# A change to a kernel

A Trainium2 kernel in Tile. Each change is traced through the code before it is run; then its result is given, and at the end why.

## The inputs

From the reference program:

~~~python
D_MODEL = 1024
BATCH = 1
SEQ = 256
DEPTH = 2
HEAD_DIM = 64
ROPE_THETA = 10000.0
SWA_HEADS = 16
SWA_KV_HEADS = 4
SWA_WINDOW = 128
SWA_BLOCK = 128
SWA_Q = SWA_HEADS * HEAD_DIM
SWA_KV = SWA_KV_HEADS * HEAD_DIM
SWA_IN = SWA_Q + 2 * SWA_KV
NSA_HEADS = 16
NSA_KV_HEADS = 4
CMP_LEN = 32
CMP_STRIDE = 16
CMP_HIDDEN = 256
SEL_BLOCK = 64
SEL_TOPN = 16
NSA_WINDOW = 512
NSA_QCHUNK = 32
SEL_FORCE = 1e4
NSA_Q = NSA_HEADS * HEAD_DIM
NSA_KV = NSA_KV_HEADS * HEAD_DIM
NSA_IN = NSA_Q + 6 * NSA_KV + 3 * NSA_HEADS
D_FF = 3584
N_EXPERTS = 8
TOP_K = 2
DN_ALPHA = (2 * DEPTH) ** 0.25
DN_BETA = (8 * DEPTH) ** -0.25
LN_EPS = 1e-5
NEG_INF = -1e30
N_EVEN = (DEPTH + 1) // 2
N_ODD = DEPTH // 2
kernel_name = 'hybrid_swa_sink_nsa_moe_deepnorm'
~~~

The reference program's inputs, by name, type and shape:

~~~text
x: float32 [1, 256, 1024]
a_w_in: float32 [1, 1024, 1536]
a_w_out: float32 [1, 1024, 1024]
a_sinks: float32 [1, 16]
b_w_in: float32 [1, 1024, 2608]
b_w_out: float32 [1, 1024, 1024]
b_cmp_pos_k: float32 [1, 32, 64]
b_cmp_pos_v: float32 [1, 32, 64]
b_cmp_k_w1: float32 [1, 2048, 256]
b_cmp_k_w2: float32 [1, 256, 64]
b_cmp_v_w1: float32 [1, 2048, 256]
b_cmp_v_w2: float32 [1, 256, 64]
ffn_w_gate: float32 [1, 1024, 3584]
ffn_w_up: float32 [1, 1024, 3584]
ffn_w_down: float32 [1, 3584, 1024]
moe_router: float32 [1, 1024, 8]
moe_w_gate: float32 [1, 8, 1024, 3584]
moe_w_up: float32 [1, 8, 1024, 3584]
moe_w_down: float32 [1, 8, 3584, 1024]
ln_gain: float32 [2, 2, 1024]
ln_bias: float32 [2, 2, 1024]
~~~

## The kernel

This version passes the check below. Parts that the changes do not touch are left out, as marked.

~~~python
from contextlib import ExitStack
import numpy as np
import concourse.bass as bass
import concourse.tile as tile
from concourse import mybir
from concourse._compat import with_exitstack
F32 = mybir.dt.float32
F32R = mybir.dt.float32r
BF16 = mybir.dt.bfloat16
I32 = mybir.dt.int32
AF = mybir.ActivationFunctionType
OP = mybir.AluOpType
AX = mybir.AxisListType
P = 128
S = 256
NT = S // P
D = 1024
KT = D // P
HD = 64
NH = 16
NKV = 4
G = NH // NKV
# ... lines 23 to 25 left out
NE = 8
CMP_LEN = 32
CMP_STRIDE = 16
NCMP = (S - CMP_LEN) // CMP_STRIDE + 1
CP = 16
CMP_HID = 256
SWA_IN = 1536
NSA_IN = 2608
SCALE = HD ** -0.5
ALPHA = 4 ** 0.25
# ... lines 36 to 43 stand in the diff
    inv = f32(1.0) / (f32(10000.0) ** (np.arange(0, HD, 2, dtype=f32) / f32(HD)))
# ... lines 45 to 57 stand in the diff
    c = np.arange(CP)[None, :]
    seen = ((CMP_STRIDE * c + CMP_LEN - 1 <= np.arange(S)[:, None]) & (c < NCMP)) * 1.0
    cmp_mask = np.stack([np.where(seen > 0, 0.0, NEG), seen], 1)
    fl = np.concatenate([eye, np.broadcast_to(j, (P, P)), np.broadcast_to(np.arange(NE)[None, :], (P, NE)),
                         np.full((P, 1), -0.5), (i // CP == np.arange(8)[None, :]) * 1.0], 1)
    return {"rope": rope.astype(f32), "cbf": bf.astype(bf16), "cf": fl.astype(f32),
            "cmask": cmp_mask.astype(f32)}
@with_exitstack
def trunk(ctx: ExitStack, tc: tile.TileContext, a, out, dbg=None):
    nc = tc.nc
    dbg = dbg or {}
    PE, ACT, DVE, POOL, SP = nc.tensor, nc.scalar, nc.vector, nc.gpsimd, nc.sync
    const = ctx.enter_context(tc.tile_pool(name="const", bufs=1))
    act = ctx.enter_context(tc.tile_pool(name="act", bufs=1))
    wts = ctx.enter_context(tc.tile_pool(name="wts", bufs=1))
# ... lines 73 to 127 stand in the diff
        PE.matmul(ps, xh, wl, start=False, stop=False)
        PE.matmul(ps, xl, wh, start=False, stop=last)
    def gemm(ps, T, part, k0, kt, cols=slice(None)):
        wh, wl = part
        for k in range(wh.shape[1]):
            mm3(ps, (T[0][:, k0 + k, :], T[1][:, k0 + k, :]), (wh[:, k, cols], wl[:, k, cols]),
                k0 + k == 0, k0 + k == kt - 1)
    def new_T():
        return tuple(act.tile([P, KT, P], F32R, name=n, tag=n, bufs=2) for n in ("Th", "Tl"))
    def transposed(src):
        T = new_T()
        for h in range(2):
            ps = bank().rearrange("p (k t) -> p k t", k=4)
            for k in range(4):
                PE.transpose(ps[:, k, :], src[:, (4 * h + k) * P:(4 * h + k + 1) * P], ident)
            split(T[0][:, 4 * h:4 * h + 4, :], T[1][:, 4 * h:4 * h + 4, :], ps)
        return T
    class Lazy(dict):
        def __init__(self, make):
            super().__init__()
            self.make = make
# ... lines 149 to 174 stand in the diff
            gens = [g for g in gens if next(g, gens) is not gens]
    def together_gen(*gens):
        gens = list(gens)
        while gens:
            gens = [g for g in gens if next(g, gens) is not gens]
            yield
    def run(*gens):
        for g in gens:
            yield from g
    class Norm:
        def __init__(self, xs, i, j):
            self.xs = xs
            self.at = i, j
            self.pre = [act.tile([P, D], F32, name="x", tag="x", bufs=4) for _ in range(NT)]
            self.st = [act.tile([P, 2, 6], F32, name="st", bufs=2) for _ in range(NT)]
        def load(self, gain, bias):
            i, j = self.at
            self.gain, self.bias = gain, bias
# ... lines 193 to 199 stand in the diff
            s = slice(h * 512, (h + 1) * 512)
            DVE.scalar_tensor_tensor(self.pre[t][:, s], self.xs[t][:, s], ALPHA, ps, op0=OP.mult, op1=OP.add)
            self.stats(t, h)
        def stats(self, t, h):
            DVE.bn_stats(self.st[t][:, h, :], self.pre[t][:, h * 512:(h + 1) * 512])
        def apply(self, t):
            mv = act.tile([P, 4], F32, name="mv", bufs=2)
            DVE.bn_aggr(mv[:, 0:2], self.st[t])
            DVE.tensor_scalar_add(mv[:, 2:3], mv[:, 1:2], EPS)
            POOL.tensor_tensor(mv[:, 3:4], mv[:, 2:3], mhalf, op=OP.pow)
            for h in range(2):
                s = slice(h * 512, (h + 1) * 512)
# ... lines 212 to 234 stand in the diff
        DVE.tensor_tensor(A, A, B, op=OP.add)
        return A
    def four_T(src):
        pb = bank().rearrange("p (k t) -> p k t", k=4)
# ... lines 239 to 251 stand in the diff
        k = rotate(pool, ps, t, NKV)
        kd = pool.tile([P, 2, NKV, 2, HD], F32R, name="kd", tag="p", bufs=PB)
# ... lines 254 to 273 stand in the diff
        def add(j):
# ... lines 275 to 281 stand in the diff
                    j == 0, j == KT - 1)
# ... lines 283 to 297 stand in the diff
    def plan_swiglu(w):
        back = None
        for wg, wu, wd in w:
            for c in range(NFC):
                f = slice(c * FC, (c + 1) * FC)
                plan(wg[:, f])
                plan(wu[:, f])
                if back is not None:
                    plan(back)
                back = wd[f, :]
# ... lines 308 to 316 left out
    plan(w1s[1], False)
    plan(wb[:, KW + 280:KW + 560])
    plan(w1s[2], False)
    plan(w1s[3], False)
    for c in (0, 512):
        plan(wb[:, c:c + 512])
    for h in range(2):
        plan(wo[:, h * 512:(h + 1) * 512])
# ... lines 325 to 330 stand in the diff
    SP.dma_start(nsink[:, 0, :], a["a_sinks"].to_broadcast([P, NH]))
    DVE.tensor_scalar_mul(nsink[:, 1, :], nsink[:, 0, :], -1.0)
    with tc.tile_pool(name="swa", bufs=1) as pool:
        PT, PB = 6, 6
        kT = pool.tile([P, 2, NKV, S], F32R, name="kT")
        v = pool.tile([P, NT, NKV, HD], F32, name="v")
        qT = [pool.tile([P, NH, P], F32R, name=f"qT{t}") for t in range(NT)]
        def keys_values(ps, t):
            ps = ps.rearrange("p (h d) -> p h d", d=HD)
            ts = slice(t * P, (t + 1) * P)
            ACT.activation(v[:, t], ps[:, NKV:, :], AF.Copy)
            yield from keys(pool, kT[:, 0, :, ts], kT[:, 1, :, ts], ps[:, :NKV, :], t)
# ... lines 343 to 350 stand in the diff
                      skip_group_check=True)
            for i in range(2):
# ... lines 353 to 366 stand in the diff
                DVE.tensor_scalar(p[:, i, :], p[:, i, :], mx[:, 5, i:i + 1], None, op0=OP.mult)
            yield
            pb = bank()[:, :2 * nk]
            for k in range(t + 1):
                for i in range(2):
# ... lines 372 to 378 stand in the diff
                for i in range(2):
                    n = 2 * k + i
                    PE.matmul(po[i * HD:(i + 1) * HD, :P], v[:, k, g, :], pt[:, n * P:(n + 1) * P],
# ... lines 382 to 396 stand in the diff
            if whole:
                parts = take(2)
                for t in range(n):
                    for i, part in enumerate(parts):
                        gemm(ps[t], Ts[t], part, i * KT // 2, KT)
            else:
                for i in range(2):
                    part, = take()
                    for t in range(n):
                        gemm(ps[t], Ts[t], part, i * KT // 2, KT)
        def down(c, hTs, ys, last, between=None):
            def add(t, i, part):
                for k in range(2):
                    for o in range(2):
                        mm3(ys[t][o], (hTs[t][0][:, 2 * i + k, :], hTs[t][1][:, 2 * i + k, :]),
                            (part[0][:, k, o * 512:(o + 1) * 512], part[1][:, k, o * 512:(o + 1) * 512]),
                            c == 0 and i + k == 0, c == NFC - 1 and i + k == 2)
            if last is None:
                for i in range(2):
                    part, = take()
                    for t in range(n):
                        add(t, i, part)
                    if i == 0 and between:
                        between()
            else:
                if between:
                    between()
                parts = take(2)
# ... lines 425 to 432 stand in the diff
            for c in range(NFC):
                gs = [bank() for _ in range(n)]
                gate_up(gs, Ts, c == 0)
                hs = []
                for t in range(n):
# ... lines 438 to 457 left out
                if ys is None:
                    ys = [[bank() for _ in range(2)] for _ in range(n)]
                follow(c)
                back = (lambda between=None, c=c, hTs=hTs, ys=ys, last=last:
                        down(c, hTs, ys, last if c == NFC - 1 else None, between))
# ... lines 463 to 481 stand in the diff
            ACT.dma_start(posn[:, k, :], a[pos][0].rearrange("(k s) d -> k (s d)", s=2))
        wk2 = pool.tile([P, 2, 2, HD], F32, name="wk2")
        wv2 = pool.tile([P, 2, HD], F32, name="wv2")
        for e in range(2):
            ACT.dma_start(wk2[:, :, e, :], a["b_cmp_k_w2"][0].rearrange("(k p) d -> p k d", p=P))
        ACT.dma_start(wv2, a["b_cmp_v_w2"][0].rearrange("(k p) d -> p k d", p=P))
        gate = pool.tile([P, NT, NH, 3], F32, name="gate")
        kT = pool.tile([P, 2, NKV, 2, S], F32R, name="kT")
        v = pool.tile([P, NT, 2, NKV, HD], F32, name="v")
        qT = [pool.tile([P, NH, P], F32R, name=f"qT{t}") for t in range(NT)]
        kcc = pool.tile([P, NKV, 2, CP], F32R, name="kcc")
        vcc = pool.tile([P, 2, 4, 2, HD], F32, name="vcc")
        cT = [pool.tile([P, NKV, S], F32, name="cT", tag="p", bufs=PB) for _ in range(2)]
        def blocks_in(ps, t):
            ps = ps.rearrange("p (h d) -> p h d", d=HD)
            ds = []
            for k in range(2):
                src = rotate(pool, ps[:, :NKV, :], t, NKV) if k == 0 else ps[:, NKV:, :]
                d = pool.tile([P, NKV, 2, HD], F32, name="d", tag="pt", bufs=PT)
                ACT.activation(d, twice(src), AF.Copy)
                ds.append(d)
            yield
            for k in range(2):
                (ACT.copy if k else DVE.tensor_copy)(cT[k][:, :, t * P:(t + 1) * P], four_T(ds[k]))
        def compress():
# ... lines 507 to 514 left out
                X = pool.tile([P, CMP_LEN // 2, NKV, CP], F32, name="X", tag="p", bufs=PB)
# ... lines 516 to 559 left out
            pb = bank().rearrange("p (u d) -> p u d", d=HD)
# ... lines 561 to 568 left out
        def selected(ps, t):
            ps = ps.rearrange("p (h d) -> p h d", d=HD)
            ts = slice(t * P, (t + 1) * P)
            ACT.activation(v[:, t, 0], ps[:, NKV:, :], AF.Copy)
            yield from keys(pool, kT[:, 0, :, 0, ts], kT[:, 1, :, 0, ts], ps[:, :NKV, :], t)
        def window(ps, t):
            ts = slice(t * P, (t + 1) * P)
            ACT.activation(v[:, t, 1].rearrange("p g d -> p (g d)")[:, :24], ps[:, 256:], AF.Copy)
            yield from keys(pool, kT[:, 0, :, 1, ts], kT[:, 1, :, 1, ts],
                            ps[:, :256].rearrange("p (h d) -> p h d", d=HD), t)
        def window_gates(ps, t):
            ACT.activation(v[:, t, 1].rearrange("p g d -> p (g d)")[:, 24:], ps[:, :232], AF.Copy)
            gt = gate[:, t].rearrange("p h b -> p (h b)")
            DVE.tensor_scalar_max(gt, ps[:, 232:], -80.0)
            ACT.activation(gt, gt, AF.Exp, scale=-1.0)
# ... lines 584 to 693 stand in the diff
    rt = moe.tile([P, KT, NE], F32, name="rt")
    rt2 = moe.tile([P, KT, 2, NE], F32R, name="rt2")
    ACT.dma_start(rt, a["moe_router"][0].rearrange("(k p) e -> p k e", p=P))
# ... lines 697 to 707 stand in the diff
        DVE.tensor_tensor(lg[:, t, :], ps[:, :NE], low, op=OP.add)
    def b8(x):
        return x.unsqueeze(2).to_broadcast([P, NT, NE])
    io = iota8.unsqueeze(1).to_broadcast([P, NT, NE])
    top = moe.tile([P, 2, NT], F32, name="top")
    hot = moe.tile([P, 2, NT, NE], F32, name="hot")
    tmp = moe.tile([P, NT, NE], F32, name="tmp")
# ... lines 715 to 718 left out
        DVE.scalar_tensor_tensor(tmp, tmp, 100.0, io, op0=OP.mult, op1=OP.add)
        DVE.tensor_reduce(idx, tmp, axis=AX.X, op=OP.min)
# ... lines 721 to 730 left out
    ps = bank()
    slot = moe.tile([P, NT, NE], F32, name="slot")
# ... lines 733 to 738 left out
    ps = bank()
# ... lines 740 to 742 left out
    count = moe.tile([P, 1], I32, name="count")
# ... lines 744 to 754 left out
    DVE.tensor_tensor(gates, gates, tmp, op=OP.add)
    norm = Norm(xs, 1, 1)
    acc = norm.pre
    for t in range(NT):
        ACT.activation(acc[t], xs[t], AF.Copy, scale=ALPHA)
    norm.load(*(act.tile([P, D], F32, name="x", tag="x", bufs=4) for _ in range(2)))
    class Expert:
        def __init__(self, slot_e, gate_e):
            self.slot, self.gate = slot_e, gate_e
        def gather(self):
# ... lines 765 to 776 left out
            ps = bank()
            for t in range(NT):
                PE.transpose(ps[:, t * P:(t + 1) * P], pick[:, t, :].bitcast(F32), ident)
            self.back = moe.tile([P, NT, P], F32R, name="back", bufs=2)
            ACT.activation(self.back, ps[:, :NT * P].rearrange("p (t q) -> p t q", t=NT), AF.Copy)
            ps = bank()
            for t in range(NT):
# ... lines 784 to 799 stand in the diff
    def job(e):
        def follow(c):
            if c == NFC - 2 and e + 1 < len(experts):
                experts[e + 1].gather()
        return Lazy(lambda t: experts[e].T), follow, experts[e].combine
    swiglu(moe, [job(e) for e in range(len(experts))], 1, 2)
    if dbg.get("over", True):
        over = nc.values_load(count[0:1, :], min_val=0, max_val=S)
        with tc.If(over > CAP):
            DVE.tensor_scalar_add(slot, slot, -float(CAP))
            with tc.For_i(0, NE, 1) as e:
                own_e = moe.tile([P, 2, NT, 1], F32, name="own_e")
                DVE.tensor_copy(own_e[:, 0], slot[:, :, bass.ds(e, 1)])
# ... lines 813 to 820 stand in the diff
    for t in range(NT):
        for h in range(2):
            norm.stats(t, h)
        norm.apply(t)
        SP.dma_start(out[0, t * P:(t + 1) * P, :], acc[t])
# ... lines 826 to 843 left out
~~~

## The check

Each version is built for the chip and then run in the instruction-level simulator with its race detector on. The run must end, and the outputs must be finite and agree with the reference within bounds. A version can fail by a data race, a semaphore race, a deadlock, NaN or inf, wrong values, a read of memory that it has not written, or a refusal by the build. The simulator fills memory that was never written with NaN and refuses most reads of bytes that still belong to an earlier tile. Tile gives a tile its slot at its first write; tiles of one tag take their slots in the order in which the code first writes them, while other ready work may be reordered; a deadlock over slots is found when the kernel is built.

## Change 1, to the kernel above

~~~diff
--- before.py
+++ after.py
@@ -36,8 +36,9 @@
 EPS = 1e-5
 NEG = -1e30
 CAP = 128
-RAW = 5
+RING = 10
 MORE = 4
+LAG = 3
 def constants():
     import ml_dtypes
     f32, bf16 = np.float32, ml_dtypes.bfloat16
@@ -45,13 +46,12 @@
     ang = np.arange(S, dtype=f32)[:, None] * inv[None, :].astype(f32)
     cos, sin = np.cos(ang).astype(f32), np.sin(ang).astype(f32)
     rope = np.stack([np.concatenate([cos, cos], 1), np.concatenate([-sin, sin], 1)], 1)
+    rope = np.concatenate([rope, rope * f32(SCALE)], 1)
     i, j = np.arange(P)[:, None], np.arange(P)[None, :]
     tri = np.where(j <= i, 0.0, NEG)
     upper = np.where(j > i, 0.0, NEG)
-    full = np.zeros((P, P))
     masks = np.stack([np.concatenate([tri] * 4, 1),
-                      np.concatenate([upper, tri] * 2, 1),
-                      np.concatenate([full, tri] * 2, 1)], 1)
+                      np.concatenate([upper, tri] * 2, 1)], 1)
     eye = np.eye(P)
     before = (i < j) * 1.0
     bf = np.concatenate([eye, before, np.ones((P, P)), masks.reshape(P, -1)], 1)
@@ -73,55 +73,64 @@
     psum = ctx.enter_context(tc.tile_pool(name="psum", bufs=8, space=bass.MemoryType.PSUM))
     def bank(dtype=F32):
         return psum.tile([P, 512], dtype, name="ps", tag="ps")
-    cbf = const.tile([P, 3 * P + 3 * 512], BF16, name="cbf")
+    cbf = const.tile([P, 3 * P + 2 * 512], BF16, name="cbf")
     cf = const.tile([P, 2 * P + NE + 9], F32, name="cf")
-    rope = const.tile([P, NT, 2, HD], F32, name="rope")
+    rope = const.tile([P, NT, 4, HD], F32, name="rope")
     cmask = const.tile([P, NT, 2, CP], F32, name="cmask")
     xs = [act.tile([P, D], F32, name="x", tag="x", bufs=4) for _ in range(NT)]
-    SP.dma_start(cf, a["cf"])
-    for t in range(NT):
-        SP.dma_start(xs[t], a["x"][0, t * P:(t + 1) * P, :])
+    SP.dma_start(cf[:, :P], a["cf"][:, :P])
+    SP.dma_start(xs[0], a["x"][0, :P, :])
     ident, iota, iota8, mhalf, own = (
         cf[:, :P], cf[:, P:2 * P], cf[:, 2 * P:2 * P + NE], cf[:, 2 * P + NE:2 * P + NE + 1], cf[:, 2 * P + NE + 1:])
     identb, before, ones = cbf[:, :P], cbf[:, P:2 * P], cbf[:, 2 * P:3 * P]
-    mask_tri, mask_band, mask_full = (cbf[:, 3 * P + 512 * k:3 * P + 512 * (k + 1)] for k in range(3))
+    mask_tri, mask_band = (cbf[:, 3 * P + 512 * k:3 * P + 512 * (k + 1)] for k in range(2))
     def split(hi, lo, src):
         ACT.activation(hi, src, AF.Copy)
         DVE.tensor_tensor(lo, src, hi.bitcast(F32), op=OP.subtract)
     PART = 2048
-    order, ready = [], []
-    state = {"fed": 0, "used": 0, "last": 0, "raws": 0, "more": None}
-    LIVE = 3
-    def new_raw():
-        state["raws"] += 1
+    order, raws, ready, taken = [], [], [], []
+    state = {"loaded": 0, "spare": 2, "ahead": 4, "more": None, "there": 0}
+    def slot8k():
         pool, n = state["more"] or (None, 0)
-        if state["raws"] % (RAW + n) < n:
-            return pool.tile([P, PART], F32, name="more", tag="more", bufs=n)
-        return wts.tile([P, PART], F32, name="raw", tag="raw", bufs=RAW)
-    def plan(src, exact=True):
+        if state["there"] < n:
+            state["there"] += 1
+            return pool.tile([P, PART], F32R, name="more", tag="more", bufs=n), True
+        return wts.tile([P, PART], F32R, name="w", tag="w", bufs=RING), False
+    def plan(src, exact=True, part=PART):
         kt, cols = src.shape[0] // P, src.shape[1]
-        n = max(i for i in range(1, PART // cols + 1) if kt % i == 0)
+        n = max(i for i in range(1, part // cols + 1) if kt % i == 0)
         for k0 in range(0, kt, n):
             order.append((src[k0 * P:(k0 + n) * P, :], n, cols, exact))
+    def load():
+        while state["loaded"] < len(order) and len(raws) < state["ahead"]:
+            src, n, cols, exact = order[state["loaded"]]
+            state["loaded"] += 1
+            slot, there = slot8k()
+            raw = slot.bitcast(F32)[:, :n * cols].rearrange("p (k f) -> p k f", k=n)
+            SP.dma_start(raw, src.rearrange("(k p) f -> p k f", p=P))
+            raws.append((raw, exact, there))
     def feed():
-        src, n, cols, exact = order[state["fed"]]
-        state["fed"] += 1
-        raw = new_raw()[:, :n * cols]
-        SP.dma_start(raw.rearrange("p (k f) -> p k f", k=n), src.rearrange("(k p) f -> p k f", p=P))
+        load()
+        raw, exact, there = raws.pop(0)
         if not exact:
-            ready.append((raw.rearrange("p (k f) -> p k f", k=n),))
+            ready.append(((raw,), there))
             return
-        hi, lo = (wts.tile([P, PART], F32R, name=x, tag=x, bufs=LIVE)[:, :n * cols] for x in ("hi", "lo"))
+        n, cols = raw.shape[1:]
+        (hi, a_), (lo, b_) = slot8k(), slot8k()
+        hi, lo = (x[:, :n * cols].rearrange("p (k f) -> p k f", k=n) for x in (hi, lo))
         split(hi, lo, raw)
-        ready.append(tuple(v.rearrange("p (k f) -> p k f", k=n) for v in (hi, lo)))
-    def take(count=1):
-        state["used"] += state["last"]
-        state["last"] = count
-        while state["fed"] < min(len(order), max(state["used"] + LIVE, state["used"] + count)):
+        state["there"] -= there
+        ready.append(((hi, lo), a_ + b_))
+        load()
+    def take(count=1, spare=None):
+        for _, there in taken:
+            state["there"] -= there
+        spare = state["spare"] if spare is None else spare
+        while (raws or state["loaded"] < len(order)) and len(ready) < count + spare:
             feed()
-        parts = ready[:count]
+        taken[:] = ready[:count]
         del ready[:count]
-        return parts
+        return [part for part, _ in taken]
     def mm3(ps, lhs, w, first, last):
         (xh, xl), (wh, wl) = lhs, w
         PE.matmul(ps, xh, wh, start=first, stop=False)
@@ -149,26 +158,34 @@
         def __missing__(self, t):
             self[t] = self.make(t)
             return self[t]
-    def project(Ts, width, outs, whole=False):
+    def project(Ts, width, outs, whole=0):
         outs.update({t: bank()[:, :width] for t in range(NT)})
+        k0 = 0
         if whole:
-            parts = take(2)
+            Ts[0]
+            parts = take(whole)
             for t in range(NT):
                 for i, part in enumerate(parts):
-                    gemm(outs[t], Ts[t], part, i * KT // 2, KT)
+                    gemm(outs[t], Ts[t], part, i * KT // whole, KT)
                     yield
-        else:
-            for i in range(2):
-                part, = take()
-                for t in range(NT):
-                    gemm(outs[t], Ts[t], part, i * KT // 2, KT)
-                    yield
+        while not whole and k0 < KT:
+            part, = take()
+            for t in range(NT):
+                gemm(outs[t], Ts[t], part, k0, KT)
+                yield
+            k0 += part[0].shape[1]
+    def one(g):
+        next(g, None)
+        yield
+    def after(n, g):
+        for _ in range(n):
+            yield
+        yield from g
     def weave(main, *side):
-        side = list(side)
         for _ in main:
             for g in side:
                 next(g, None)
-        together(*side)
+        return side
     def together(*gens):
         gens = list(gens)
         while gens:
@@ -193,7 +210,7 @@
             for dst, src in ((gain, a["ln_gain"]), (bias, a["ln_bias"])):
                 ACT.dma_start(dst, src[i, j:j + 1, :].to_broadcast([P, D]))
         def load_raw(self):
-            gb = new_raw()
+            gb = wts.tile([P, PART], F32, name="gb", tag="gb", bufs=1)
             self.load(gb[:, :D], gb[:, D:])
             return self
         def add(self, t, h, ps):
@@ -212,23 +229,27 @@
                 v = self.pre[t][:, s]
                 DVE.scalar_tensor_tensor(v, v, mv[:, 0:1], self.gain[:, s], op0=OP.subtract, op1=OP.mult)
                 DVE.scalar_tensor_tensor(v, v, mv[:, 3:4], self.bias[:, s], op0=OP.mult, op1=OP.add)
-    def out_half(oTs, norm):
+        def close(self, t, Ts):
+            if t == 1:
+                Ts[0]
+            self.apply(t)
+    def out_half(oTs, norm, Ts):
         ps = [bank() for _ in range(NT)]
-        parts = take(2)
+        parts = take(2, 1)
         for t in range(NT):
             for i, part in enumerate(parts):
                 gemm(ps[t], oTs[t], part, i * KT // 2, KT)
             norm.add(t, 1, ps[t])
-            norm.apply(t)
+            norm.close(t, Ts)
     def keep(name, xs):
         if name in dbg:
             for t in range(NT):
                 SP.dma_start(dbg[name][t * P:(t + 1) * P, :], xs[t])
-    def rotate(pool, ps, t, n):
+    def rotate(pool, ps, t, n, scaled=0):
         A, B = (pool.tile([P, 8, HD], F32, name="rot", tag="pt", bufs=PT)[:, :n, :] for _ in range(2))
         H = HD // 2
         def tab(k, lo, hi):
-            return rope[:, t, k, lo:hi].unsqueeze(1).to_broadcast([P, n, hi - lo])
+            return rope[:, t, 2 * scaled + k, lo:hi].unsqueeze(1).to_broadcast([P, n, hi - lo])
         DVE.tensor_tensor(A, ps, tab(0, 0, HD), op=OP.mult)
         DVE.tensor_tensor(B[:, :, :H], ps[:, :, H:], tab(1, 0, H), op=OP.mult)
         DVE.tensor_tensor(B[:, :, H:], ps[:, :, :H], tab(1, H, HD), op=OP.mult)
@@ -239,13 +260,14 @@
         for g in range(4):
             PE.transpose(pb[:, g, :], src[:, g].rearrange("p a d -> p (a d)"), ident)
         return pb
-    def queries(pool, dst, ps, t):
-        q = rotate(pool, ps.rearrange("p (h d) -> p h d", d=HD), t, 8)
+    def queries(pool, dst, ps, t, gap=1):
+        q = rotate(pool, ps.rearrange("p (h d) -> p h d", d=HD), t, 8, 1)
         qs = pool.tile([P, 8, 2, HD], F32R, name="qs", tag="p", bufs=PB)
         split(qs[:, :, 0, :], qs[:, :, 1, :], q)
-        yield
-        ACT.activation(dst[:, 0:4, :], four_T(qs[:, 0:4].bitcast(F32)), AF.Copy)
-        DVE.tensor_copy(dst[:, 4:8, :], four_T(qs[:, 4:8].bitcast(F32)))
+        for _ in range(gap):
+            yield
+        for h in (0, 4):
+            ACT.activation(dst[:, h:h + 4, :], four_T(qs[:, h:h + 4].bitcast(F32)), AF.Copy)
     def twice(k):
         return k.unsqueeze(2).to_broadcast([P, NKV, 2, HD])
     def keys(pool, hi, lo, ps, t):
@@ -254,20 +276,16 @@
         split(kd[:, 0], kd[:, 1], twice(k))
         yield
         ACT.activation(hi, four_T(kd[:, 0].bitcast(F32)), AF.Copy)
-        DVE.tensor_copy(lo, four_T(kd[:, 1].bitcast(F32)))
+        ACT.activation(lo, four_T(kd[:, 1].bitcast(F32)), AF.Copy)
     def attention(units, done):
         units = list(units)
         n = len(units)
-        for i in range(n + 2):
-            if i < n:
-                next(units[i])
-            if 0 <= i - 1 < n:
-                next(units[i - 1])
-            if 0 <= i - 2 < n:
-                next(units[i - 2], None)
-                done(i - 2)
-            if i < n:
-                next(units[i])
+        for i in range(n + LAG + 1):
+            for back in (1, LAG, 0, LAG + 1):
+                if 0 <= i - back < n:
+                    next(units[i - back], None)
+                    if back == LAG + 1:
+                        done(i - back)
             yield
     def out_first(oTs, norm):
         ps, cur = [], []
@@ -275,7 +293,7 @@
             if j == 0:
                 ps.extend(bank() for _ in range(NT))
             if j % 4 == 0:
-                cur[:] = take()
+                cur[:] = take(1, 1 + j // 4)
             wh, wl = cur[0]
             for t in range(NT):
                 mm3(ps[t], (oTs[t][0][:, j, :], oTs[t][1][:, j, :]), (wh[:, j % 4, :], wl[:, j % 4, :]),
@@ -283,15 +301,20 @@
                 if j == KT - 1:
                     norm.add(t, 0, ps[t])
         return add
-    def pairs(unit, oTs, norm):
+    def pairs(units, oTs, norm):
         add = out_first(oTs, norm)
+        every, ends = [], {}
+        for j in range(KT):
+            every += units(j)
+            ends[len(every) - 1] = j
         def done(i):
-            if i % NT == 0 and i >= NT:
-                add(i // NT - 1)
-        yield from attention((unit(t, j) for j in range(KT) for t in range(NT)), done)
+            if ends.get(i, 0) > 0:
+                add(ends[i] - 1)
+        yield from attention(every, done)
         add(KT - 1)
     wa, wo = a["a_w_in"][0], a["a_w_out"][0]
-    for c in (1024, 0, 512):
+    plan(wa[:, 1024:1536], part=PART // 2)
+    for c in (0, 512):
         plan(wa[:, c:c + 512])
     for h in range(2):
         plan(wo[:, h * 512:(h + 1) * 512])
@@ -325,6 +348,12 @@
     plan_swiglu([(a["moe_w_gate"][0, e], a["moe_w_up"][0, e], a["moe_w_down"][0, e])
                  for e in range(dbg.get("experts", NE))])
     Ts = Lazy(lambda t: transposed(xs[t]))
+    state["ahead"] = 2
+    load()
+    SP.dma_start(xs[1], a["x"][0, P:, :])
+    state["ahead"] = 4
+    load()
+    SP.dma_start(cf[:, P:], a["cf"][:, P:])
     SP.dma_start(cbf, a["cbf"])
     SP.dma_start(rope, a["rope"].rearrange("(t p) k d -> p t k d", p=P))
     nsink = const.tile([P, 2, NH], F32, name="nsink")
@@ -343,8 +372,8 @@
         def unit(t, j):
             g, nk = j // 2, (t + 1) * P
             hs = slice(2 * j, 2 * j + 2)
-            mx = pool.tile([P, 6, 2], F32, name="mx", bufs=4)
-            p = pool.tile([P, 2, S], F32, name="p", tag="p2", bufs=4)[:, :, :nk]
+            mx = pool.tile([P, 6, 2], F32, name="mx", bufs=6)
+            p = pool.tile([P, 2, S], F32, name="p", tag="p2", bufs=5)[:, :, :nk]
             ps = bank()[:, :2 * nk]
             s = ps.rearrange("p (h k) -> p h k", h=2)
             PE.matmul(ps, identb, (mask_band if t else mask_tri)[:, :2 * nk], start=True, stop=False,
@@ -353,14 +382,13 @@
                 for part in range(2):
                     PE.matmul(s[:, i, :], qT[t][:, 2 * j + i, :], kT[:, part, g, :nk], start=False,
                               stop=i == 1 and part == 1, skip_group_check=True)
-            DVE.tensor_reduce(mx[:, 0, :], s, axis=AX.X, op=OP.max)
-            DVE.scalar_tensor_tensor(mx[:, 1, :], mx[:, 0, :], -SCALE, nsink[:, 1, hs], op0=OP.mult, op1=OP.min)
+            DVE.tensor_reduce(mx[:, 0, :], s, axis=AX.X, op=OP.max, negate=True)
+            DVE.tensor_tensor(mx[:, 1, :], mx[:, 0, :], nsink[:, 1, hs], op=OP.min)
+            for i in range(2):
+                ACT.activation(p[:, i, :], s[:, i, :], AF.Exp, bias=mx[:, 1, i:i + 1], accum_out=mx[:, 4, i:i + 1])
+            yield
             DVE.tensor_tensor(mx[:, 2, :], mx[:, 1, :], nsink[:, 0, hs], op=OP.add)
-            for i in range(2):
-                ACT.activation(p[:, i, :], s[:, i, :], AF.Exp, bias=mx[:, 1, i:i + 1], scale=SCALE,
-                               accum_out=mx[:, 4, i:i + 1])
             ACT.activation(mx[:, 3, :], mx[:, 2, :], AF.Exp)
-            yield
             DVE.tensor_tensor(mx[:, 5, :], mx[:, 3, :], mx[:, 4, :], op=OP.add)
             DVE.reciprocal(mx[:, 5, :], mx[:, 5, :])
             for i in range(2):
@@ -372,7 +400,7 @@
                     n = 2 * k + i
                     PE.transpose(pb[:, n * P:(n + 1) * P], p[:, i, k * P:(k + 1) * P], ident)
             pt = pool.tile([P, 2 * S], F32, name="pt", tag="pt", bufs=PT)[:, :2 * nk]
-            (ACT.copy if j % 2 else DVE.tensor_copy)(pt, pb)
+            ACT.activation(pt, pb, AF.Copy)
             yield
             po = bank()
             for k in range(t + 1):
@@ -382,15 +410,19 @@
                               start=k == 0, stop=k == t, skip_group_check=True)
             split(oTs[t][0][:, j, :], oTs[t][1][:, j, :], po[:, :P])
         ps_kv, ps_q = {}, [{}, {}]
-        for _ in project(Ts, 512, ps_kv, True):
+        for _ in project(Ts, 512, ps_kv, 4):
             pass
-        weave(project(Ts, 512, ps_q[0]), run(*(keys_values(ps_kv[t], t) for t in range(NT))))
-        weave(project(Ts, 512, ps_q[1]), run(*(queries(pool, qT[t][:, 0:8, :], ps_q[0][t], t) for t in range(NT))))
-        oTs = [new_T() for t in range(NT)]
+        together(*weave(project(Ts, 512, ps_q[0]), run(*(keys_values(ps_kv[t], t) for t in range(NT)))))
+        oTs = Lazy(lambda t: new_T())
         norm = Norm(xs, 0, 0).load_raw()
-        together(run(*(queries(pool, qT[t][:, 8:16, :], ps_q[1][t], t) for t in range(NT))), pairs(unit, oTs, norm))
-    out_half(oTs, norm)
-    xs = norm.pre
+        att = pairs(lambda j: [unit(0, j), unit(1, j)], oTs, norm)
+        rest = weave(project(Ts, 512, ps_q[1]),
+                     run(*(queries(pool, qT[t][:, 0:8, :], ps_q[0][t], t) for t in range(NT))), after(2, att))
+        together(*rest, *(after(t, queries(pool, qT[t][:, 8:16, :], ps_q[1][t], t, 3)) for t in range(NT)))
+    x1 = norm.pre
+    Ts = Lazy(lambda t: transposed(x1[t]))
+    out_half(oTs, norm, Ts)
+    xs = x1
     keep("x1", xs)
     def swiglu(pool, jobs, n, hbufs):
         def gate_up(ps, Ts, whole):
@@ -425,8 +457,7 @@
                 for t in range(n):
                     for i, part in enumerate(parts):
                         add(t, i, part)
-                    for o in range(2):
-                        last(t, o, ys[t][o])
+                    last(t, ys[t])
         back = None
         for job, (Ts, follow, last) in enumerate(jobs):
             ys = None
@@ -463,19 +494,18 @@
         back()
     with tc.tile_pool(name="ffn", bufs=1) as pool:
         norm = Norm(xs, 0, 1).load_raw()
-        def add_ffn(t, o, ps):
-            norm.add(t, o, ps)
-            if o == 1:
-                norm.apply(t)
-        x1 = xs
-        swiglu(pool, [(Lazy(lambda t: transposed(x1[t])), lambda c: None, add_ffn)], NT, 2 * NT)
-    xs = norm.pre
+        x2 = norm.pre
+        Tb = Lazy(lambda t: transposed(x2[t]))
+        def add_ffn(t, ys):
+            for o in range(2):
+                norm.add(t, o, ys[o])
+            norm.close(t, Tb)
+        swiglu(pool, [(Ts, lambda c: None, add_ffn)], NT, 2 * NT)
+    xs, Ts = norm.pre, Tb
     keep("x2", xs)
     SP.dma_start(cmask, a["cmask"].rearrange("(t p) k c -> p t k c", p=P))
-    x2 = xs
-    Ts = Lazy(lambda t: transposed(x2[t]))
     with tc.tile_pool(name="nsa", bufs=1) as pool:
-        PT, PB = 6, 4
+        PT, PB = 8, 4
         posT = pool.tile([P, 2, CMP_LEN // 2], F32, name="posT")
         posn = pool.tile([CMP_LEN // 2, 2, P], F32, name="posn")
         for k, pos in enumerate(("b_cmp_pos_k", "b_cmp_pos_v")):
@@ -584,110 +614,111 @@
             DVE.tensor_scalar_add(gt, gt, 1.0)
             DVE.reciprocal(gt, gt)
             yield
-        pcTs = Lazy(lambda t: pool.tile([P, 2, P], F32, name=f"pcT{t}"))
-        def compressed(t, u):
+        pcT = pool.tile([P, NT, 2, P], F32, name="pcT")
+        def compressed(u):
             hs = slice(8 * u, 8 * u + 8)
-            ps = bank()[:, :256].rearrange("p (h a c) -> p h a c", h=8, c=CP)
-            for i in range(8):
-                PE.matmul(ps[:, i].rearrange("p a c -> p (a c)"), qT[t][:, 8 * u + i, :],
-                          kcc[:, 2 * u + i // G].rearrange("p a c -> p (a c)"), start=True, stop=True)
-            pc = pool.tile([P, 8, CP], F32, name="pc", bufs=2)
-            sm = pool.tile([P, 3, 8], F32, name="sm", bufs=2)
+            ps = bank().rearrange("p (t h a c) -> p t h a c", t=NT, h=8, c=CP)
+            for t in range(NT):
+                for i in range(8):
+                    PE.matmul(ps[:, t, i].rearrange("p a c -> p (a c)"), qT[t][:, 8 * u + i, :],
+                              kcc[:, 2 * u + i // G].rearrange("p a c -> p (a c)"), start=True, stop=True)
+            pc = pool.tile([P, NT, 8, CP], F32, name="pc", bufs=1)
+            sm = pool.tile([P, 3, NT, 8], F32, name="sm", bufs=1)
             def over(k):
-                return cmask[:, t, k, :].unsqueeze(1).to_broadcast([P, 8, CP])
+                return cmask[:, :, k, :].unsqueeze(2).to_broadcast([P, NT, 8, CP])
             def per_head(x):
-                return x.unsqueeze(2).to_broadcast([P, 8, CP])
-            DVE.tensor_tensor(pc, ps[:, :, 0, :], over(0), op=OP.add)
-            DVE.tensor_tensor(pc, pc, ps[:, :, 1, :], op=OP.add)
-            DVE.tensor_reduce(sm[:, 0, :], pc, axis=AX.X, op=OP.max)
-            DVE.tensor_tensor(pc, pc, per_head(sm[:, 0, :]), op=OP.subtract)
-            ACT.activation(pc, pc, AF.Exp, scale=SCALE)
+                return x.unsqueeze(3).to_broadcast([P, NT, 8, CP])
+            DVE.tensor_tensor(pc, ps[:, :, :, 0, :], over(0), op=OP.add)
+            DVE.tensor_tensor(pc, pc, ps[:, :, :, 1, :], op=OP.add)
+            DVE.tensor_reduce(sm[:, 0], pc, axis=AX.X, op=OP.max)
+            DVE.tensor_tensor(pc, pc, per_head(sm[:, 0]), op=OP.subtract)
+            ACT.activation(pc, pc, AF.Exp)
             yield
             DVE.tensor_tensor(pc, pc, over(1), op=OP.mult)
-            DVE.tensor_reduce(sm[:, 1, :], pc, axis=AX.X, op=OP.add)
-            DVE.tensor_scalar_max(sm[:, 1, :], sm[:, 1, :], 1e-30)
-            DVE.reciprocal(sm[:, 1, :], sm[:, 1, :])
-            DVE.tensor_tensor(sm[:, 2, :], sm[:, 1, :], gate[:, t, hs, 0], op=OP.mult)
-            DVE.tensor_tensor(pc, pc, per_head(sm[:, 2, :]), op=OP.mult)
-            yield
-            pb = bank()[:, :P]
-            PE.transpose(pb, pc.rearrange("p h c -> p (h c)"), ident)
-            DVE.tensor_copy(pcTs[t][:, u, :], pb)
-        def unit(t, j):
-            g, nk = j // 2, (t + 1) * P
-            per = 2 if t == 0 else 1
-            mx = pool.tile([P, 4, 2, 2], F32, name="mx", bufs=4)
-            p = pool.tile([P, 2, 2, S], F32, name="p", tag="p", bufs=PB)[:, :, :, :nk]
-            views = []
-            for b in range(2 // per):
-                ps = bank()
-                s = ps.rearrange("p (h b k) -> p h b k", h=per, b=2)
-                diagonal = ps.rearrange("p (n k) -> p n k", k=nk)[:, :, t * P:]
-                mask = [diagonal, identb, mask_tri[:, :2 * per * P].rearrange("p (n k) -> p n k", k=P)]
-                if t == 0:
-                    PE.matmul(*mask, start=True, stop=False, skip_group_check=True)
-                for i in range(per):
-                    for part in range(2):
-                        PE.matmul(s[:, i], qT[t][:, 2 * j + per * b + i, :], kT[:, part, g, :, :nk],
-                                  start=t > 0 and part == 0, stop=t == 0 and i + part == per, skip_group_check=True)
-                if t > 0:
-                    PE.matmul(*mask, start=False, stop=True, skip_group_check=True)
-                hs = slice(per * b, per * (b + 1))
-                DVE.tensor_reduce(mx[:, 0, hs, :], s, axis=AX.X, op=OP.max)
-                DVE.tensor_scalar_mul(mx[:, 1, hs, :], mx[:, 0, hs, :], -SCALE)
-                for i in range(per):
-                    k = per * b + i
-                    for br in range(2):
-                        ACT.activation(p[:, k, br, :], s[:, i, br, :], AF.Exp, bias=mx[:, 1, k, br:br + 1],
-                                       scale=SCALE, accum_out=mx[:, 2, k, br:br + 1])
-            yield
-            DVE.reciprocal(mx[:, 3], mx[:, 2])
-            DVE.tensor_tensor(mx[:, 3], mx[:, 3], gate[:, t, 2 * j:2 * j + 2, 1:3], op=OP.mult)
-            for i in range(2):
+            DVE.tensor_reduce(sm[:, 1], pc, axis=AX.X, op=OP.add)
+            DVE.tensor_scalar_max(sm[:, 1], sm[:, 1], 1e-30)
+            DVE.reciprocal(sm[:, 1], sm[:, 1])
+            DVE.tensor_tensor(sm[:, 2], sm[:, 1], gate[:, :, hs, 0], op=OP.mult)
+            DVE.tensor_tensor(pc, pc, per_head(sm[:, 2]), op=OP.mult)
+            yield
+            yield
+            pb = bank()[:, :NT * P].rearrange("p (t q) -> p t q", t=NT)
+            for t in range(NT):
+                PE.transpose(pb[:, t, :], pc[:, t].rearrange("p h c -> p (h c)"), ident)
+            ACT.activation(pcT[:, :, u, :], pb, AF.Copy)
+        sums = {}
+        def unit(t, j, heads):
+            g, nk, n = j // 2, (t + 1) * P, len(heads)
+            hs = slice(2 * j + heads[0], 2 * j + heads[0] + n)
+            mx = pool.tile([P, 3, 2, 2], F32, name="mx", bufs=6)[:, :, :n, :]
+            p = pool.tile([P, 512], F32, name="p", tag="pt", bufs=PT).rearrange("p (h b k) -> p h b k", h=n, b=2)
+            ps = bank()
+            s = ps.rearrange("p (h b k) -> p h b k", h=n, b=2)
+            diagonal = ps.rearrange("p (n k) -> p n k", k=nk)[:, :, t * P:]
+            mask = [diagonal, identb, mask_tri[:, :2 * n * P].rearrange("p (n k) -> p n k", k=P)]
+            if t == 0:
+                PE.matmul(*mask, start=True, stop=False, skip_group_check=True)
+            for i, h in enumerate(heads):
+                for part in range(2):
+                    PE.matmul(s[:, i], qT[t][:, 2 * j + h, :], kT[:, part, g, :, :nk],
+                              start=t > 0 and part == 0, stop=t == 0 and i + part == n, skip_group_check=True)
+            if t > 0:
+                PE.matmul(*mask, start=False, stop=True, skip_group_check=True)
+            DVE.tensor_reduce(mx[:, 0], s, axis=AX.X, op=OP.max, negate=True)
+            for i in range(n):
                 for br in range(2):
-                    DVE.tensor_scalar(p[:, i, br, :], p[:, i, br, :], mx[:, 3, i, br:br + 1], None, op0=OP.mult)
-            yield
-            pts = []
-            for k in range(t + 1):
-                pb = bank().rearrange("p (b i q) -> p b i q", b=2, i=2)
+                    ACT.activation(p[:, i, br, :], s[:, i, br, :], AF.Exp, bias=mx[:, 0, i, br:br + 1],
+                                   accum_out=mx[:, 1, i, br:br + 1])
+            yield
+            DVE.reciprocal(mx[:, 2], mx[:, 1])
+            DVE.tensor_tensor(mx[:, 2], mx[:, 2], gate[:, t, hs, 1:3], op=OP.mult)
+            for i in range(n):
                 for br in range(2):
-                    for i in range(2):
-                        PE.transpose(pb[:, br, i, :], p[:, i, br, k * P:(k + 1) * P], ident)
-                pt = pool.tile([P, 2, 2, P], F32, name="pt", tag="pt", bufs=PT)
-                (ACT.copy if k else DVE.tensor_copy)(pt, pb)
-                pts.append(pt)
-            yield
-            po = bank()[:, :P]
-            PE.matmul(po, vcc[:, j // 4, j % 4].rearrange("p e d -> p (e d)"), pcTs[t][:, j // 4, :], start=True,
-                      stop=False, skip_group_check=True)
-            for k in range(t + 1):
-                for br in range(2):
-                    for i in range(2):
-                        PE.matmul(po[i * HD:(i + 1) * HD, :], v[:, k, br, g, :], pts[k][:, br, i, :], start=False,
-                                  stop=k == t and br == 1, skip_group_check=True)
-            split(oTs[t][0][:, j, :], oTs[t][1][:, j, :], po)
+                    DVE.tensor_scalar(p[:, i, br, :], p[:, i, br, :], mx[:, 2, i, br:br + 1], None, op0=OP.mult)
+            yield
+            steps = [(i, br, k) for k in range(t + 1) for br in range(2) for i in range(n)]
+            pb = bank()
+            for m, (i, br, k) in enumerate(steps):
+                PE.transpose(pb[:, m * P:(m + 1) * P], p[:, i, br, k * P:(k + 1) * P], ident)
+            pt = pool.tile([P, 512], F32, name="pt", tag="pt", bufs=PT)
+            ACT.activation(pt, pb, AF.Copy)
+            yield
+            if heads[0] == 0:
+                sums[t, j] = bank()[:, :P]
+            po = sums[t, j]
+            for m, (i, br, k) in enumerate(steps):
+                h = heads[i]
+                PE.matmul(po[h * HD:(h + 1) * HD, :], v[:, k, br, g, :], pt[:, m * P:(m + 1) * P],
+                          start=k + br == 0, stop=False, skip_group_check=True)
+            if heads[-1] == 1:
+                PE.matmul(po, vcc[:, j // 4, j % 4].rearrange("p e d -> p (e d)"), pcT[:, t, j // 4, :], start=False,
+                          stop=True, skip_group_check=True)
+                split(oTs[t][0][:, j, :], oTs[t][1][:, j, :], po)
         ps = [{} for _ in range(6)]
-        for _ in project(Ts, 512, ps[0], True):
+        for _ in project(Ts, 512, ps[0], 2):
             pass
-        weave(project(Ts, 512, ps[1]), run(*(blocks_in(ps[0][t], t) for t in range(NT))))
         comp = compress()
-        weave(project(Ts, 280, ps[2]), run(*(selected(ps[1][t], t) for t in range(NT))))
+        together(*weave(project(Ts, 512, ps[1]), run(*(blocks_in(ps[0][t], t) for t in range(NT)), one(comp))))
+        together(*weave(project(Ts, 280, ps[2]), run(one(comp), *(selected(ps[1][t], t) for t in range(NT)))))
         next(comp)
+        together(*weave(project(Ts, 280, ps[3]), run(*(window(ps[2][t], t) for t in range(NT)))))
         next(comp)
-        next(comp)
-        weave(project(Ts, 280, ps[3]), run(*(window(ps[2][t], t) for t in range(NT))))
-        next(comp)
-        weave(project(Ts, 512, ps[4]), comp, run(*(window_gates(ps[3][t], t) for t in range(NT))))
-        weave(project(Ts, 512, ps[5]), run(*(queries(pool, qT[t][:, 0:8, :], ps[4][t], t) for t in range(NT)),
-                                           together_gen(*(compressed(t, 0) for t in range(NT)))))
-        oTs = [new_T() for t in range(NT)]
+        together(*weave(project(Ts, 512, ps[4]), run(one(comp), *(window_gates(ps[3][t], t) for t in range(NT)), one(comp))))
+        state.update(spare=1, ahead=5)
+        oTs = Lazy(lambda t: new_T())
         norm = Norm(xs, 1, 0).load_raw()
-        together(run(*(queries(pool, qT[t][:, 8:16, :], ps[5][t], t) for t in range(NT)),
-                     together_gen(*(compressed(t, 1) for t in range(NT)))), pairs(unit, oTs, norm))
+        att = pairs(lambda j: [unit(1, j, (0,)), unit(1, j, (1,)), unit(0, j, (0, 1))], oTs, norm)
+        rest = weave(project(Ts, 512, ps[5]),
+                     run(one(comp), *(queries(pool, qT[t][:, 0:8, :], ps[4][t], t) for t in range(NT))), after(2, att))
+        together(compressed(0), *rest,
+                 *(after(t, queries(pool, qT[t][:, 8:16, :], ps[5][t], t, 3)) for t in range(NT)),
+                 after(7, compressed(1)))
     moe = ctx.enter_context(tc.tile_pool(name="moe", bufs=1))
-    state["more"] = (moe, MORE)
-    out_half(oTs, norm)
-    xs = norm.pre
+    state.update(more=(moe, MORE), spare=2, ahead=RING + MORE - 6)
+    x3 = norm.pre
+    Ts = Lazy(lambda t: transposed(x3[t]))
+    out_half(oTs, norm, Ts)
+    xs = x3
     keep("x3", xs)
     if dbg.get("stop") == "x3":
         return
@@ -697,11 +728,10 @@
     split(rt2[:, :, 0, :], rt2[:, :, 1, :], rt)
     lg = moe.tile([P, NT, NE], F32, name="lg")
     for t in range(NT):
-        T = transposed(xs[t])
         ps = bank()
         for k in range(KT):
             for part in range(2):
-                PE.matmul(ps[:, :2 * NE], T[part][:, k, :], rt2[:, k].rearrange("p a e -> p (a e)"),
+                PE.matmul(ps[:, :2 * NE], Ts[t][part][:, k, :], rt2[:, k].rearrange("p a e -> p (a e)"),
                           start=k + part == 0, stop=k + part == KT)
         low = moe.tile([P, NE], F32, name="low", bufs=2)
         DVE.tensor_copy(low, ps[:, NE:2 * NE])
@@ -784,16 +814,20 @@
                 PE.matmul(ps[:, :1], pick[:, t, :].bitcast(F32), self.gate(t), start=t == 0, stop=t == NT - 1)
             self.share = moe.tile([P, 1], F32, name="share", bufs=2)
             DVE.tensor_copy(self.share, ps[:, :1])
-        def combine(self, _, o, y):
-            s = slice(o * 512, (o + 1) * 512)
-            yh, yl = (moe.tile([P, 512], F32R, name=x, tag=x, bufs=2) for x in ("yh", "yl"))
-            ACT.activation(yh, y, AF.Identity, scale=self.share)
-            DVE.scalar_tensor_tensor(yl, y, self.share, yh.bitcast(F32), op0=OP.mult, op1=OP.subtract)
-            for t in range(NT):
-                ps = bank()
-                PE.matmul(ps, self.back[:, t, :], yh, start=True, stop=False)
-                PE.matmul(ps, self.back[:, t, :], yl, start=False, stop=True)
-                DVE.tensor_tensor(acc[t][:, s], acc[t][:, s], ps, op=OP.add)
+        def combine(self, _, ys):
+            parts = []
+            for y in ys:
+                yh, yl = (moe.tile([P, 512], F32R, name=x, tag=x, bufs=2) for x in ("yh", "yl"))
+                ACT.activation(yh, y, AF.Identity, scale=self.share)
+                DVE.scalar_tensor_tensor(yl, y, self.share, yh.bitcast(F32), op0=OP.mult, op1=OP.subtract)
+                parts.append((yh, yl))
+            for o, (yh, yl) in enumerate(parts):
+                s = slice(o * 512, (o + 1) * 512)
+                for t in range(NT):
+                    ps = bank()
+                    PE.matmul(ps, self.back[:, t, :], yh, start=True, stop=False)
+                    PE.matmul(ps, self.back[:, t, :], yl, start=False, stop=True)
+                    DVE.tensor_tensor(acc[t][:, s], acc[t][:, s], ps, op=OP.add)
     experts = [Expert(lambda t, e=e: slot[:, t, e:e + 1], lambda t, e=e: gates[:, t, e:e + 1])
                for e in range(dbg.get("experts", NE))]
     experts[0].gather()
@@ -813,8 +847,8 @@
                 DVE.tensor_copy(own_e[:, 1], gates[:, :, bass.ds(e, 1)])
                 x = Expert(lambda t: own_e[:, 0, t, :], lambda t: own_e[:, 1, t, :])
                 x.gather()
-                del order[:], ready[:]
-                state.update(fed=0, used=0, last=0)
+                del order[:], raws[:], ready[:], taken[:]
+                state.update(loaded=0, there=0)
                 plan_swiglu([tuple(a[w][0, bass.ds(e, 1)].rearrange("a r c -> (a r) c")
                                    for w in ("moe_w_gate", "moe_w_up", "moe_w_down"))])
                 swiglu(moe, [(Lazy(lambda t: x.T), lambda c: None, x.combine)], 1, 2)
~~~

### Trace

**Step 1. Hunks in diff order.**
- Constants: `RAW` becomes `RING = 10`, and `LAG = 3` is new. `rope` gains a SCALE-multiplied copy; `masks` loses `full`.
- Weights: tags raw, hi and lo become one tag `w` of 10 slots of 8 KiB. There are lists `raws`, `ready`, `taken`, and `state` has `spare`, `ahead`, `there`. The start-up DMAs are split.
- `project(whole=0)` takes a count. `one`, `after` and a `weave` that returns its sides are new.
- `Norm.load_raw` uses tag `gb`. `close` and `out_half(Ts)` build `Ts[0]` early.
- `rotate(scaled)`, `queries(gap)`: more copies move to ACT.
- `attention` gets a lag of 3; `pairs` takes a list of units per j.
- SWA unit: `negate=True` maximum, exps without scale, mx bufs 6, p2 bufs 5. The phase schedule is rewoven.
- swiglu's `last(t, ys)` now takes both banks.
- NSA: PT 8, one `pcT` tile, `compressed(u)` covers both t, units are split by `heads`, `sums` banks are shared between head units, and the weave is new.
- MoE: `more`, `ahead` 8, router uses `Ts`, `combine` takes two halves. The overflow loop resets lists.

**Step 2. Scaling.** Is SCALE applied exactly once? `rope` is [S, 4, 64], and the tile is `[P, NT, 4, HD]`. `tab` reads row `2 * scaled + k`; queries pass 1, so rows 2 and 3; keys pass 0. All printed exps drop `scale=SCALE`, and `nsink[:, 1]` is the negated sink in the same units. `mx[:,0]` is already −max, and min with −sink gives −max(max, sink). Once only, so values agree. The masks 0 and −1e30 are unaffected.

**Step 3. Masks and cbf width.** The width 3·128 + 2·512 matches eye, before, ones and two masks. For t = 0 the SWA unit uses `mask_tri[:, :256]`, for t = 1 the whole band mask. `mask_full` has no printed user left.

**Step 4. Ring, first take.** `take(4)` with spare 2 wants 6 ready parts. Raws 0..3 hold 4 slots. Feed 1 adds 2 (6), frees raw0, loads raw4 (6). Feed 2 peaks at 8, feed 3 at 10, then 10 after its load. Feed 4 needs two more. What can free them? Parts 0..2 are read by gemms for t = 0 and t = 1 that depend only on `Ts` and those parts, so they are ready work and may go ahead. They release 6 slots. Feed 6 then peaks at parts 3, 4 (4) + raws (4) + 2 = 10. It fits.

**Step 5. Ring, steady state and pairs.** After `take()`, taken 2 + ready 4 + raws 4 = 10. The next feed needs the taken part's slots, whose gemms stand earlier in the code. `take(2)` with spare 2 needs one part of the taken pair released, and its gemms do not depend on the blocked split. No cycle appears in what is printed.

**Step 6. Weave in SWA: is qT written before the units read it?** `project` for 512 columns has parts of 2048/512 = 4 k-tiles, so two parts and two t: 4 yields. Sides are `run(queries t0, queries t1)` and `after(2, att)`.
- Trip 1: t0 rotates and yields; `after` yields.
- Trip 2: t0 writes `qT[0]`, t1 rotates; `after` yields again.
- Trip 3: t1 writes `qT[1]`; then att i = 0, `unit(0, 0)` reads `qT[0]`.
- Trip 4: i = 1, `unit(1, 0)` reads `qT[1]`.

Each read follows its write. The later heads: `queries(…, 3)` for t = 0 writes on round 4, for t = 1 on round 5. The units of j = 4 begin at i = 8, which is round 7. Ordered.

**Step 7. Names in the NSA weave.** The banks `ps[4][t]` exist when the argument generators are built, since project 4 has been drained. `ps[5][t]` is read only after the weave. Both close.

**Step 8. The same count in NSA.** Main is `project(Ts, 512, ps[5])`. `for c in (0, 512): plan(wb[:, c:c + 512])` again gives two parts, 4 yields. The first side is `run(one(comp), *(queries(pool, qT[t][:, 0:8, :], ps[4][t], t) …))`. The second is `after(2, att)`. `one` does `next(g, None)` and then always yields, whether or not comp has work left.
- Trip 1: `one(comp)` steps comp and yields; `after` yields.
- Trip 2: `one` ends; queries t0 rotate, split, yield; `after` yields.
- Trip 3: t0 writes `qT[0]`; queries t1 rotate and split, then yield before their copies. Then att starts with i = 0. Of the backs (1, 3, 0, 4) only 0 is in range: `next(units[0])`.
- Trip 4: queries t1 write `qT[1][:, 0:8]`.

Which unit is units[0]? `[unit(1, j, (0,)), unit(1, j, (1,)), unit(0, j, (0, 1))]`: it is `unit(1, 0, (0,))`. Its first segment, with no yield before it, issues `PE.matmul(s[:, i], qT[t][:, 2 * j + h, :], …)` with t = 1, j = 0, h = 0, that is `qT[1][:, 0, :]`.

**Step 9. Does anything else write qT[1] earlier?** The NSA `qT` is a fresh list from the "nsa" pool, `pool.tile([P, NH, P], F32R, name=f"qT{t}")`. The printed writers are `queries(…, 0:8)` and `queries(…, 8:16)`. The second group comes only in the final `together`. Could the weave have started att later? `after` spends exactly two nexts. Could the side order help? `run` goes first in each trip, already counted. The extra `one(comp)` delays the queries by one trip, and the t = 1 unit was put first in the list, so the slack of step 6 is gone. At trip 3, `qT[1]` has had no write at all in program order, so the tracked dependency is not a read after write; the later ACT copy becomes a write after this read. The tile has no slot from a first write either. The comp body is partly left out, but compress builds kcc and vcc and has to finish before the queries matter; nothing printed suggests that it writes `qT`.

**Step 10. Remaining NSA places.** `compressed(0)` runs in the first `together` round, after both queries. `compressed(1)` starts at round 8, after the round-5 write of the upper heads. `sums[t, j]` is opened by head 0 with `start=k + br == 0`, on partitions 0–63, and by head 1 on 64–127: different quadrants, so one `first_mm` does not clear the other's bits by the PSUM page's zero region. The closing vcc matmul accumulates on both. For t = 0 both heads use one unit. Sound.

**Step 11. MoE.** `combine` uses yh and yl with bufs 2, two halves live; fits. The overflow loop clears the lists and sets `there` to 0; the slots already held are only read by earlier work.

**Step 12. Weighing.** Scaling, ring and PSUM sums close. The finding of step 8 is certain from the printed loop counts: the first NSA score matmul for t = 1 reads `qT[1]` before any write to it. It should surface as a read of memory never written, either when the tile is traced or in the simulator. A build that reports it as an unplaced tile or a stuck schedule is the lesser alternative. The forecast is failure by an unwritten read.

Verdict before the run: it reads memory that it has not written, or goes out of bounds (chance of passing: 6 in 100).

### Result

The version read memory that it had not written, or went out of bounds.

~~~text
RuntimeError: Attempt to read data for sbuf tensor qT1_2667 (id: 333) accessed memory that's potentially conflicting with
  - pt_886 (line 402, id: 121)
~~~

## Trying a fix

Step 8 found this fault. The message's `qT1_2667` is the NSA `qT[1]`, read by `units[0]` on trip 3; `pt_886` (line 402, id 121) is the SWA probability tile whose bytes it was to reuse. `after(2, att)` must let one more trip pass.

~~~diff
--- before.py
+++ after.py
@@ -710,5 +710,5 @@
         att = pairs(lambda j: [unit(1, j, (0,)), unit(1, j, (1,)), unit(0, j, (0, 1))], oTs, norm)
         rest = weave(project(Ts, 512, ps[5]),
-                     run(one(comp), *(queries(pool, qT[t][:, 0:8, :], ps[4][t], t) for t in range(NT))), after(2, att))
+                     run(one(comp), *(queries(pool, qT[t][:, 0:8, :], ps[4][t], t) for t in range(NT))), after(3, att))
         together(compressed(0), *rest,
                  *(after(t, queries(pool, qT[t][:, 8:16, :], ps[5][t], t, 3)) for t in range(NT)),
~~~

On trip 4 the query side runs first and writes `qT[1][:, 0:8]`; only then does `att` issue `unit(1, 0, (0,))`. Later units move back one round, so reads of the upper heads and of `pcT` keep more slack. At most five `pt` slots serve units and two serve a rotation, within `PT = 8`. The left-out `compress` body and the MoE ring remain untested in the simulator, because the first fault may have hidden them there. Chance of passing: 80 in 100.

The patched version passed the check.

The check passed, which confirms the order on trip 4 and reports no second fault behind the first; the patched version was not run on a chip. It cures the fault and gives up one trip of overlap between `project` and `att`. "`after(2, att)` must let one more trip pass" is too strong: by the printed order, `one(comp)` as a side of its own, ahead of the queries, would also put the t = 1 copies first; no run tested that.

## Why change 1 failed

The deciding rule is the check's own: most reads of bytes that still belong to an earlier tile are refused, and this matmul's read is one of them. Tile orders conflicting accesses as the code issues them, so it cannot move a later write ahead of a read of the same bytes. Before the change, `weave` drained the lower-head queries before `pairs` began.

A chip would be harmed: the matmul would take stale bytes as queries of head 0 for the 128 rows of t = 1 and give wrong scores (not run).

The trace in hindsight. Step 8 decided it, and its counts hold. Step 6 gives the contrast: in SWA the t = 1 copies come on trip 3 and `unit(1, 0)` on trip 4. Only the form forecast in step 12 is off: it expected a read of memory never written, while the message reports bytes that still belong to an earlier tile. Its lesser alternative, an unplaced tile or a stuck schedule at build, did not occur. Step 9 rested partly on left-out lines of `compress`, and the message settles that nothing there had written all the bytes of `qT[1]` that the matmul read. Steps 4, 5, 10 and 11 found no fault in the ring, the NSA sums and the MoE; the patched version keeps those lines and passed.

To carry over. When generators are interleaved with fixed delays, recount for each weave the trip on which every tile is first written and first read, especially where a step is put in front of the writer or the order of the consumers changes.
